# A change to a kernel

A Trainium2 kernel in raw Bass for eight cores. Each change is traced through the code before it is run; then its result is given, and at the end why.

## The inputs

From the reference program:

~~~python
D_MODEL = 1024
BATCH = 16
SEQ = 2048
DEPTH = 2
EPS = 1e-6
POOL_WINDOWS = (2, 4, 8, 16)
POOL_GROUPS = 4
POOL_DH = D_MODEL // 8
POOL_WIDTH = POOL_GROUPS * POOL_DH
CONV_WIDTH = D_MODEL // 2
CONV_K = 3
AB_IN = POOL_WIDTH + 3 * CONV_WIDTH
AB_OUT = POOL_WIDTH + CONV_WIDTH
SGU_CHUNK = 128
SGU_GROUPS = 4
SGU_DH = D_MODEL // 8
SGU_WIDTH = SGU_GROUPS * SGU_DH
SB_HEADS = 8
SB_DH = 64
SB_WIDTH = SB_HEADS * SB_DH
SB_BLOCK = 128
CD_IN = 2 * SGU_WIDTH + 3 * SB_WIDTH
CD_OUT = SGU_WIDTH + SB_WIDTH
D_FF = 4 * D_MODEL
N_AB = (DEPTH + 1) // 2
N_CD = DEPTH // 2
kernel_name = 'hybrid_pool_conv_sgu_stickbreak_trunk'
def setup_inputs(seed: int = 0) -> dict:
    key = jax.random.key(seed)
    ks = jax.random.split(key, 20)
    nrm = jax.random.normal
    f32 = jnp.float32
    res_scale = 1.0 / math.sqrt(2 * DEPTH)
    return {
        'x': nrm(ks[0], (BATCH, SEQ, D_MODEL), f32),
        'mix_norm_g': 1.0 + 0.01 * nrm(ks[1], (DEPTH, D_MODEL), f32),
        'mlp_norm_g': 1.0 + 0.01 * nrm(ks[2], (DEPTH, D_MODEL), f32),
        'ab_w_in': nrm(ks[3], (N_AB, D_MODEL, AB_IN), f32) * D_MODEL ** -0.5,
        'pool_w': nrm(ks[4], (N_AB, POOL_GROUPS, POOL_DH, POOL_DH), f32) * POOL_DH ** -0.5,
        'pool_scale': 1.0 + 0.02 * nrm(ks[5], (N_AB, POOL_GROUPS, POOL_DH), f32),
        'conv_w': nrm(ks[6], (N_AB, CONV_K, CONV_WIDTH), f32) * CONV_K ** -0.5,
        'conv_b': 0.01 * nrm(ks[7], (N_AB, CONV_WIDTH), f32),
        'ab_w_out': nrm(ks[8], (N_AB, AB_OUT, D_MODEL), f32) * AB_OUT ** -0.5 * res_scale,
        'cd_w_in': nrm(ks[9], (N_CD, D_MODEL, CD_IN), f32) * D_MODEL ** -0.5,
        'sgu_norm_g': 1.0 + 0.01 * nrm(ks[10], (N_CD, SGU_WIDTH), f32),
        'sgu_norm_b': 0.01 * nrm(ks[11], (N_CD, SGU_WIDTH), f32),
        'sgu_w': nrm(ks[12], (N_CD, SGU_GROUPS, SGU_CHUNK, SGU_CHUNK), f32) * SGU_CHUNK ** -0.5,
        'sgu_b': 1.0 + 0.01 * nrm(ks[13], (N_CD, SGU_GROUPS, SGU_CHUNK), f32),
        'cd_w_out': nrm(ks[14], (N_CD, CD_OUT, D_MODEL), f32) * CD_OUT ** -0.5 * res_scale,
        'mlp_w1': nrm(ks[15], (DEPTH, D_MODEL, D_FF), f32) * D_MODEL ** -0.5,
        'mlp_w2': nrm(ks[16], (DEPTH, D_FF, D_MODEL), f32) * D_FF ** -0.5 * res_scale,
        'final_norm_g': 1.0 + 0.01 * nrm(ks[17], (D_MODEL,), f32),
    }
~~~

## The kernel

This version passes the check below. Parts that the changes do not touch are left out, as marked.

~~~python
import contextlib
import numpy as np
import concourse.bass as bass
import concourse.mybir as mybir
from concourse.bass_utils import run_bass_kernel_spmd
F32 = mybir.dt.float32
BF16 = mybir.dt.bfloat16
AF = mybir.ActivationFunctionType
ALU = mybir.AluOpType
NCORES = 8
SEQ = 2048
D = 1024
NSEQ = 2
EPS = 1e-6
RING = 16
HT = 1024
NT = 2
NST = 10
NW = 2
NWT = 8
NB1 = 108
NB2 = 72
NBLK = NB1 + NB2
NCF = 128
ZB = (0, 1, 2)
NRMB = (3, 4)
DB = (5, 6, 7)
MIXW = 0.35
AVLAG = 10
def _blk(W, col0):
    return np.ascontiguousarray(
        W[:, col0:col0 + 128].reshape(8, 128, 128).transpose(1, 0, 2)).reshape(128, 1024)
def _mov(W, col0):
    m = np.ascontiguousarray(
        W[:, col0:col0 + 512].reshape(8, 128, 512).transpose(1, 0, 2)).reshape(128, 4, 1024)
    return [np.ascontiguousarray(m[:, i]) for i in range(4)]
def _mlp_blocks(inp, l):
    w1 = inp["mlp_w1"][l]
    w2 = inp["mlp_w2"][l]
    out = []
    for p in range(2):
        for j in range(16):
            out.append(_blk(w1, (p * 16 + j) * 128))
        for c in range(8):
            for q in range(2):
                r0 = p * 2048 + q * 1024
                out.append(_blk(w2[r0:r0 + 1024], c * 128))
    return out
def _prep_weights(inp):
# ... lines 50 to 73 left out
    def col8(v):
        return v.reshape(8, 128).T
# ... lines 76 to 89 left out
    cf = np.concatenate([gv, rc.reshape(128, 64)], axis=1).astype(np.float32)
    cg = np.concatenate([
        np.tile(inp["sgu_norm_g"][0].reshape(1, 512), (128, 1)),
        np.tile(inp["sgu_norm_b"][0].reshape(1, 512), (128, 1)),
        np.tile(inp["sgu_b"][0].reshape(1, 512), (128, 1)),
# ... lines 95 to 101 left out
    tril = np.tile((j <= k).astype(np.float32), (1, 4))
    sg = np.concatenate([wT, tril], axis=1).astype(np.float32)
    return dict(wblk=wblk, cf=cf, cb=cb, sg=sg, cg=cg)
class Port:
    def __init__(self, eng, sem):
        self.eng = eng
        self.sem = sem
        self.seen = {}
    def wait_ge(self, name, v):
        if v > self.seen.get(name, 0):
            self.eng.wait_ge(self.sem[name], v)
            self.seen[name] = v
class Plan:
# ... lines 115 to 119 left out
        self.pend = []
# ... lines 121 to 130 left out
        self.h_in = [[None] * NT for _ in range(8)]
        self.h_out = [[[] for _ in range(NT)] for _ in range(8)]
        self.xn_v = [[("xn", 0)] * 8 for _ in range(NT)]
        self.xn_mm = [0] * NT
# ... lines 135 to 139 left out
        self.mix_mm = [0] * NT
# ... lines 141 to 146 left out
        self.md = {}
# ... lines 148 to 152 left out
    def up(self, name, by=1):
        self.n[name] = self.n.get(name, 0) + by
        return self.n[name]
    def now(self, name):
        return self.n.get(name, 0)
    def put(self, k, **f):
        f["k"] = k
        self.steps.append(f)
        return f
    def later(self, d, fn, key=None):
        self.pend.append((self.tick + d, self.seq, key, fn))
        self.seq += 1
    def _go(self, item):
        self.pend.remove(item)
        item[3]()
    def step(self):
        self.tick += 1
        while True:
            due = [p for p in self.pend if p[0] <= self.tick]
            if not due:
                break
            self._go(min(due, key=lambda p: p[:2]))
    def need(self, key):
        while any(p[2] == key for p in self.pend):
            self._go(min(self.pend, key=lambda p: p[:2]))
    def prefetch(self, upto=None, after=None):
        while self.blk_next < min(self.blk_done + RING, len(self.blk_seq)) and (upto is None or self.blk_next < upto):
            gb = self.blk_next
            if gb == 2:
                self.put("ldcb", after=after)
            slot = gb % RING
            self.slot_use[slot] = self.up(("ring", slot), 16)
            self.put("ldw", slot=slot, b=self.blk_seq[gb], after=after, mm=self.slot_end[slot])
            self.blk_next += 1
    def take(self, n):
        if self.blk_use + n > self.blk_next:
            self.need("ldw")
        gb = self.blk_use
        self.blk_use += n
        assert self.blk_use <= self.blk_next, (self.blk_use, self.blk_next, self.blk_done)
        return [((gb + i) % RING, self.slot_use[(gb + i) % RING]) for i in range(n)]
    def release(self, n=1):
        def go():
            self.blk_done += n
            self.prefetch()
        self.later(2, go, "ldw")
    def open_bank(self):
        b = self.bank_rr
        self.bank_rr = (b + 1) % 3
        return dict(bank=DB[b], free=self.bank_out[b], slot_b=b)
    def dense(self, k, by, of, t, slots, bank=None, half=None, **f):
        b = bank or self.open_bank()
        mm = self.now("mm") + 1 if half == 0 else self.up("mm")
        for sl, _ in slots:
            self.slot_end[sl] = mm
        need = None
        if of == "xn":
            need = list(self.xn_v[t])
            self.xn_mm[t] = mm
        elif of == "mix":
            need = self.mix_v[t][8:16] if half == 1 else self.mix_v[t][0:8]
            self.mix_mm[t] = mm
        g = self.put(k, bank=b["bank"], free=b["free"], of=of, t=t, slots=slots, need=need, mm=mm, half=half, **f)
        if half != 0:
            g["ev"] = self.up(by)
            self.bank_out[b["slot_b"]] = (by, g["ev"])
        return g
    def stile(self):
        i = self.nst
        self.nst = (i + 1) % NST
        return i
    def rtile(self):
        i = self.nfree
        self.nfree = (i + 1) % 3
        return 7 + i
    def setup(self):
        self.put("ones")
        self.up("cst", 1 + NW)
        for c in range(8):
            self.load_x(0, 0, c, 0, ("sp", "act")[c % 2])
            if c == 1:
                self.put("ldcf")
        for gb in range(RING):
            self.prefetch(gb + 1, after=5 if gb < 2 else 7)
        for c in range(8):
            self.load_x(0, 0, c, 1, "sp", wring=5)
        self.put("ldsg")
    def load_cg(self):
        self.up("cg", 16)
        self.put("ldcg", diff=2 * self.unit)
    def setup_late(self):
        self.load_cg()
        self.put("wmt")
        self.wmt_v = self.up("pl")
    def load_x(self, s, f, c, t, eng="sp", wring=None):
        self.h_in[c][t] = (("h", c, t), self.up(("h", c, t), 16))
        self.put("ldx", s=s, f=f, c=c, t=t, eng=eng, wring=wring, out=self.h_out[c][t])
        self.h_out[c][t] = []
    def load_h(self, s, f, c, t):
        self.h_in[c][t] = (("h", c, t), self.up(("h", c, t), 16))
        self.put("ldh", s=s, f=f, c=c, t=t, out=self.h_out[c][t], hs=self.hsp_v[s, f, c, t])
        self.h_out[c][t] = []
    def spill_h(self, s, f, c, t):
        v = self.up(("hs", c, t), 16)
        self.hsp_v[s, f, c, t] = v
        self.put("sph", s=s, f=f, c=c, t=t, dev=self.h_in[c][t])
        self.h_out[c][t] = self.h_out[c][t] + [(("hs", c, t), v)]
    def load_next(self, nxt, c, t):
        if nxt is None:
            return
        kind, s, f = nxt
        if kind == 1:
            self.load_x(s, f, c, t)
        else:
            self.load_h(s, f, c, t)
    def load_mix(self, s, f, t):
        v = self.up(("mx", t), 16)
        self.put("ldm", s=s, f=f, t=t, mm=self.mix_mm[t], cs=self.mix_cs[t], md=[self.md[s, f, c, t] for c in (0, 4, 5, 6, 7)])
        self.mix_v[t][0:8] = [(("mx", t), v)] * 8
    def store_xn(self, t):
        v = self.up(("xs", t), 16)
        self.put("stx", t=t, xn=self.xn_v[t][7])
        self.xn_st[t] = (("xs", t), v)
    def load_xn(self, t):
        v = self.up(("xl", t), 16)
        self.put("ldn", t=t, mm=self.xn_mm[t], xs=self.xn_st[t])
        self.xn_v[t] = [(("xl", t), v)] * 8
    def norm_sum(self, c, t, d=1, lag=2):
        key = ("sum", t)
        if c == 0:
            self.nrm += 1
        m = self.nrm % 2
        def square():
            i = self.nsq % 4
            self.nsq += 1
            one0 = self.sq_end[i]
            self.sq_end[i] = self.up("one_plan")
            sq = self.up("sq")
            self.put("square", c=c, t=t, i=i, h=self.h_in[c][t], one=one0)
            def summ():
                one = self.up("one")
                self.put("sum", c=c, i=i, sq=sq, m=m, free=self.rm_end[m])
                if c == 7:
                    self.put("rms", m=m, one=one, ln=self.up("ln"))
                    self.rms_v = self.up("rms")
                    self.rms_m = m
            self.later(lag, summ, key)
        self.later(d, square, key)
    def norm_apply(self, t, gcol, final=None, nxt=None, every=2, spill=False):
        self.need(("sum", t))
        rms, m = self.rms_v, self.rms_m
        ends = []
        self.rm_end[m] = ends
        def apply(k):
            g = gcol + k
            if final is None:
                v = ("xn", self.up("xn"))
                xs = [e for e in (self.xn_st[t], self.xn_out[t][k]) if e]
                self.put("apply", c=k, t=t, g=g, m=m, rms=rms, mm=self.xn_mm[t], xs=xs)
                self.xn_v[t][k] = v
                self.h_out[k][t] = self.h_out[k][t] + [v]
            else:
                place = "h" if nxt is None or nxt[0] == 1 else ("xn" if k < 4 else "hid")
                v = ("fin", self.up("fin"))
                e = (("out", k, t), self.up(("out", k, t), 16))
                self.put("final", c=k, t=t, g=g, m=m, rms=rms, s=final[0], f=final[1], fin=v[1], place=place,
                         mm=max(self.xn_mm[t], self.mix_mm[t]))
                self.h_out[k][t] = self.h_out[k][t] + [e if place == "h" else v]
                if place == "xn":
                    self.xn_out[t][2 * k] = self.xn_out[t][2 * k + 1] = e
                elif place == "hid":
                    self.hid_out[t][2 * k - 8] = self.hid_out[t][2 * k - 7] = e
            if k == 7:
                ends.append(v)
                if spill:
                    self.store_xn(t)
            if final is not None and place == "h":
                self.later(9 + k // every, lambda: self.load_next(nxt, k, t))
            else:
                self.load_next(nxt, k, t)
        for k in range(8):
            self.later(1 + k // every, (lambda k: (lambda: apply(k)))(k), ("xn", t))
    def out_proj(self, before=None, after=None, order=tuple(range(8))):
        slots = self.take(8)
        for t in range(NT):
            if before is not None:
                before(t)
            for c in range(8):
                g = self.dense("res", "dev", "mix", t, [slots[c]], c=c, order=order, h=self.h_in[c][t])
                self.h_in[c][t] = ("dev", g["ev"])
                self.step()
                self.norm_sum(c, t)
                if t == NT - 1:
                    self.release()
                yield 1
            after(t)
    def mlp(self, gcol, fin, after, reload=False):
        for p in range(2):
            slots = self.take(16)
            for t in range(NT):
                self.need(("xn", t))
                free = self.mix_mm[t]
                cs = self.mix_cs[t]
                for j in range(16):
                    r = self.rtile()
                    by_act = j % 2 == 1
                    g = self.dense("up", "aev", "xn", t, [slots[j]], c=j, r=r, rfree=self.st_end[r], mix=free, cs=cs,
                                   by_act=by_act, pl=self.mixer_pl, ho=self.hid_out[t][j - 8] if j >= 8 else None)
                    self.mix_v[t][j] = v = ("hia", self.up("hia")) if by_act else ("hid", self.up("hid"))
                    self.st_end[r] = [v]
# ... lines 363 to 388 left out
    def mixer0(self, s, f):
        slots = self.take(16)
        for t in range(NT):
# ... lines 392 to 395 left out
            for i in range(4):
# ... lines 397 to 421 left out
                src, tmp = (s1, s2) if g % 2 == 0 else (s2, s1)
                def pooled(a=a, src=src, tmp=tmp, g=g, head=head, vi=vi, pl=pl2, s1=s1, s2=s2, t=t, free=free, cs=cs):
                    pb0 = self.now("pb")
                    pb = self.up("pb", 3 if head else 1)
                    self.put("pooled", a=a, src=src, tmp=tmp, g=g, head=head, vi=vi, pl=pl, pb=pb0, mm=self.vb_end[vi])
                    for x in (a, s1, s2):
                        self.st_end[x] = [("pb", pb), ("pl", pl)]
                    def poolmm():
                        m = self.dense("pm", "aev", "pb", t, [], vi=vi, g=g, pb=pb, mix=free, cs=cs)
                        self.vb_end[vi] = m["mm"]
                        self.mix_v[t][g] = ("aev", m["ev"])
                    self.later(5, poolmm, ("m0", t))
# ... lines 434 to 445 left out
        self.mixer_pl = self.now("pl")
    def d1a(self, s, f, first, nxt, spill):
        if first:
            for t in range(NT):
# ... lines 450 to 459 left out
        yield from self.out_proj(before=lambda t: self.need(("m0", t)), after=lambda t: self.later(3, lambda: self.norm_apply(t, 8), ("xn", t)),
                                 order=(4, 3, 5, 2, 6, 1, 7, 0))
        def fin(c, t):
            self.norm_sum(c, t)
            self.spill_h(s, f, c, t)
        def after(t):
            self.later(3, lambda: self.norm_apply(t, 16, nxt=nxt, spill=spill), ("xn", t))
            if spill:
                self.load_mix(nxt[1], nxt[2], t)
        yield from self.mlp(8, fin, after)
    def p1(self, s, f, nxt, loaded=False):
        uv = [[0] * 4 for _ in range(NT)]
        vnb_v = [0] * 4
        def sgu(n, st, vi):
            t = n // 4
            g = self.dense("sg", "dev", "vnb", t, [], n=n, st=st, vi=vi, pl=vnb_v[vi], u=max(uv[t]), wmt=self.wmt_v, cg=cg)
            sg = self.up("sg")
            self.vb_end[vi] = g["mm"]
            self.st_end[st] = [("sg", sg)]
            if n % 4 == 3:
                v = self.up(("cs", t), 16)
                self.mix_cs[t] = v
                self.put("stc", s=s, f=f, t=t, sg=sg)
                self.md[s, f, 0, t] = (("cs", t), v)
# ... lines 484 to 494 left out
            def norm2():
                vn = self.up("vn")
                p0 = self.now("pl")
                vnb_v[vi] = self.up("pl", 2)
                self.put("norm2", st=st, vi=vi, pw=pw, vn=vn, pl=p0, mm=self.vb_end[vi], cg=cg)
# ... lines 500 to 550 left out
        if nxt[0] == 1:
            self.later(2, lambda: self.norm_apply(1, 0), ("xn", 1))
    def d2(self, s, f, nxt, then):
        yield from self.out_proj(after=lambda t: self.later(3, lambda: self.norm_apply(t, 24), ("xn", t)))
        def fin(c, t):
            self.norm_sum(c, t)
        def after(t):
            self.later(3, lambda: self.norm_apply(t, 32, final=(s, f), nxt=nxt), ("xn", t))
            if then is not None:
                self.need("att" if t == 1 else "none")
                self.load_mix(then[0], then[1], t)
        yield from self.mlp(24, fin, after, reload=nxt is not None and nxt[0] == 1)
        if nxt is None:
            self.need(("xn", 0))
            self.need(("xn", 1))
    def attention(self, s, f):
        units = []
# ... lines 568 to 576 left out
        def slot(k):
# ... lines 578 to 582 left out
            if x["first"]:
                L = ck + 1
# ... lines 585 to 594 left out
            def scan():
                self.put("scan", qfree=qfree, gone=gone, **x)
            def diff():
                self.put("diff", **x)
            def turn():
                slot = n % NWT
                x["tr"] = self.up(("tr", slot), 16)
                if self.w_end[slot] is None:
                    self.w_own[slot]["av"]()
                self.put("turn", av=self.w_end[slot], **x)
                self.w_end[slot] = None
                self.w_own[slot] = chain
            def av():
                if not chain["u"]:
                    return
                vv = max(self.V_v[0:x["qb"] + 1])
                g = self.dense("av", "aev", "wt", t, [], chain=list(chain["u"]), a=a, qb=x["qb"], i=x["i"], vv=vv)
                self.av_mm = g["mm"]
                for y in chain["u"]:
                    self.w_end[y["n"] % NWT] = g["mm"]
                if x["i"] == 3:
                    v = self.up(("ds", a, t), 16)
                    self.put("std", s=s, f=f, a=a, t=t, aev=g["ev"])
                    self.md[s, f, 4 + a, t] = (("ds", a, t), v)
                chain["u"] = []
            self.later(1, scan, "att")
            self.later(2, diff, "att")
            self.later(3, turn, "att")
            if k == len(units) - 1:
                self.later(5, self.load_cg, "att")
            if x["last"]:
                chain["av"] = av
                self.later(AVLAG, av, "att")
                state["chain"] = dict(u=[], av=None)
            assert nkb
        return len(units), slot
    def make(self):
        A, B = 0, 1
# ... lines 633 to 636 left out
        def window(gens, total, att):
            n, done, k = 0, 0, 0
            if att is not None:
                n, slot = self.attention(*att)
            for gen in gens:
                for w in gen:
                    done += w
                    while k < n and k < n * done / total:
                        slot(k)
                        k += 1
            assert k == n, (k, n, done)
            self.need("att")
        d1w, d2w = 32 * MIXW + 144, 144
        window([self.d1a(A, 0, True, (1, A, 1), False), self.p1(A, 0, (1, A, 1), False)], 1, None)
        window([self.d1a(A, 1, False, (1, B, 0), False)], d1w - AVLAG - 5, (A, 0))
        window([self.p1(A, 1, (1, B, 0), False)], 1, None)
        window([self.d1a(B, 0, False, (2, A, 0), True), self.d2(A, 0, (1, B, 1), None)], d1w + d2w - AVLAG - 5, (A, 1))
        window([self.p1(B, 0, (1, B, 1), True)], 1, None)
        window([self.d1a(B, 1, False, (2, A, 1), False)], d1w - AVLAG - 5, (B, 0))
        window([self.p1(B, 1, (2, A, 1), False)], 1, None)
        window([self.d2(A, 1, (2, B, 0), (B, 0)), self.d2(B, 0, (2, B, 1), (B, 1))], 2 * d2w - AVLAG - 15, (B, 1))
        window([self.d2(B, 1, None, None)], 1, None)
        assert self.blk_use == len(self.blk_seq), (self.blk_use, len(self.blk_seq))
        return self
class Builder:
    def __init__(self):
        nc = self.nc = bass.Bass("TRN2", target_bir_lowering=False)
        self.xT = nc.dram_tensor("xT", [NSEQ, D, SEQ], F32, kind="ExternalInput").ap()
        self.wblk = nc.dram_tensor("wblk", [NBLK, 128, 1024], F32, kind="ExternalInput").ap()
        self.cf_d = nc.dram_tensor("cf", [128, NCF], F32, kind="ExternalInput").ap()
        self.cb_d = nc.dram_tensor("cb", [128, 1024], F32, kind="ExternalInput").ap()
        self.sg_d = nc.dram_tensor("sg", [128, 1024], F32, kind="ExternalInput").ap()
        self.cg_d = nc.dram_tensor("cg", [128, 1536], F32, kind="ExternalInput").ap()
        self.oT = nc.dram_tensor("oT", [NSEQ, D, SEQ], F32, kind="ExternalOutput").ap()
        self.hsp = nc.dram_tensor("hsp", [NSEQ, 2, 128, 8, HT], F32, kind="Internal").ap()
        self.mixd = nc.dram_tensor("mixd", [NSEQ, 2, 128, 8, HT], BF16, kind="Internal").ap()
        self.xnd = nc.dram_tensor("xnd", [128, 8, HT], BF16, kind="Internal").ap()
# ... lines 674 to 677 left out
    def sb(self, name, shape, dt, off=None):
        n = 1
        for s in shape[1:]:
            n *= s
        nbytes = n * (4 if dt == F32 else 2)
        nbytes = (nbytes + 31) // 32 * 32
        if off is None:
            off = self.off
            self.off += nbytes
            assert self.off <= self.lim, (name, self.off)
        return self.nc.alloc_sbuf_tensor_at(name, list(shape), dt, offset=off)
    def _alloc(self):
        nc = self.nc
        sb = self.sb
        self.hT = sb("hT", [128, 8, HT], F32)
        xn_off = self.off
        self.xn = sb("xn", [128, 8, HT], BF16)
        self.xnf = sb("xnf", [128, 8, HT // 2], F32, off=xn_off)
        hid_off = self.off
        self.hid = sb("hid", [128, 16, HT], BF16)
# ... lines 698 to 703 left out
        self.cf = sb("cfs", [128, NCF], F32)
# ... lines 705 to 709 left out
        self.st = [sb("st%d" % i, [128, 528], F32, off=free_half + 2112 * i) for i in range(7)]
# ... lines 711 to 721 left out
        ps = [nc.alloc_psum_tensor("ps%d" % i, [128, 1024], F32) for i in range(4)]
        self.bank = [ps[i // 2][:, (i % 2) * 512:(i % 2) * 512 + 512] for i in range(8)]
    def final_tile(self, w):
        c, t = w["c"], w["t"]
        if w["place"] == "h":
            return self.hT[:, c, t * 512:(t + 1) * 512].rearrange("p (a b) -> p a b", a=2)
        if w["place"] == "xn":
            return self.xnf[:, 2 * c:2 * c + 2, t * 256:(t + 1) * 256]
        return self.hidf[:, 2 * c:2 * c + 2, t * 256:(t + 1) * 256]
    def tensor(self, eng, sem):
        P = Port(eng, sem)
        bank, wring, xn, hid = self.bank, self.wring, self.xn, self.hid
        P.wait_ge("cst", 1)
        for w in self.plan.steps:
            k = w["k"]
            if k in ("xb", "gc", "a", "gb", "res", "up", "down", "u", "q", "kk"):
# ... lines 738 to 746 left out
                for i, c in enumerate(order):
                    P.wait_ge(*w["need"][c])
                    ins = eng.matmul(out, lhsT=wring[:, slot, c * 128:(c + 1) * 128], rhs=src[:, c0 + c, ts],
                                     start=(i == 0 and half != 1), stop=(i == 7 and half != 0))
                if half != 0:
                    ins.then_inc(sem["mm"], 1)
            elif k in ("v", "V"):
# ... lines 754 to 757 left out
                for c in range(8):
                    slot, v = w["slots"][c // 2]
                    P.wait_ge(("ring", slot), v)
                    P.wait_ge(*w["need"][c])
                    ins = eng.matmul(out, lhsT=xn[:, c, ns], rhs=wring[:, slot, (c % 2) * 512:(c % 2) * 512 + 512],
                                     start=(c == 0), stop=(c == 7))
                ins.then_inc(sem["mm"], 1)
# ... lines 765 to 770 left out
                           start=True, stop=True).then_inc(sem["mm"], 1)
            elif k == "sg":
                P.wait_ge(*w["free"])
                P.wait_ge("pl", max(w["pl"], w["wmt"]))
                out, vnb = bank[w["bank"]], self.vb[w["vi"]]
                for g in range(4):
# ... lines 777 to 779 left out
                ins.then_inc(sem["mm"], 1)
# ... lines 781 to 788 left out
            elif k == "z":
                n, a, width = w["n"], w["a"], w["w"]
                qs = slice((w["qb"] % 8) * 128, (w["qb"] % 8 + 1) * 128)
                ks = slice(w["ck"] * 512, w["ck"] * 512 + width)
                P.wait_ge("aev", max(w["qv"], w["kv"]))
                for h in range(2):
                    m = 2 * n + h
# ... lines 796 to 800 left out
            elif k == "av":
# ... lines 802 to 806 left out
                for x in chain:
                    nkb = x["w"] // 128
                    for kb in range(nkb):
                        b = x["ck"] * 4 + kb
                        rows = 127 if b == w["qb"] else 128
                        for h in range(2):
                            ins = eng.matmul(out[h * 64:(h + 1) * 64, 0:128],
                                             lhsT=self.V[0:rows, b, a * 128 + h * 64:a * 128 + (h + 1) * 64],
                                             rhs=self.WT[x["n"] % NWT][0:rows, h * nkb + kb, :],
                                             start=(x["first"] and kb == 0), stop=(x["last"] and kb == nkb - 1),
                                             skip_group_check=True)
                ins.then_inc(sem["mm"], 1)
    def scalar(self, eng, sem):
        P = Port(eng, sem)
        bank, st, hid, cf = self.bank, self.st, self.hid, self.cf
        def clear(ends):
            for e in ends or ():
                P.wait_ge(*e)
        for w in self.plan.steps:
            k = w["k"]
            if k == "ldx" and w["eng"] == "act":
                c, t = w["c"], w["t"]
                tok = w["f"] * HT + t * 512
                eng.dma_start(out=self.hT[:, c, t * 512:(t + 1) * 512],
                              in_=self.xT[w["s"], c * 128:(c + 1) * 128, tok:tok + 512]).then_inc(sem["h", c, t], 16)
            elif k == "xb":
                clear(w["rfree"])
                P.wait_ge("mm", w["mm"])
                eng.activation(out=st[w["xb"]][:, 0:512], in_=bank[w["bank"]], func=AF.Copy).then_inc(sem["aev"], 1)
            elif k == "a":
                clear(w["rfree"])
                P.wait_ge("mm", w["mm"])
                eng.activation(out=st[w["a"]][:, 16:528], in_=bank[w["bank"]], func=AF.Copy).then_inc(sem["aev"], 1)
            elif k == "pm":
                g, t = w["g"], w["t"]
                P.wait_ge("mm", max(w["mm"], w["mix"]))
                P.wait_ge(("cs", t), w["cs"])
                eng.activation(out=hid[:, g, t * 512:(t + 1) * 512], in_=bank[w["bank"]], func=AF.Copy,
                               scale=cf[:, 40 + g:41 + g]).then_inc(sem["aev"], 1)
            elif k == "up":
                r, t = st[w["r"]], w["t"]
                clear(w["rfree"])
                P.wait_ge("mm", w["mm"])
                eng.activation(out=r[:, 0:512], in_=bank[w["bank"]], func=AF.Relu).then_inc(sem["aev"], 1)
                if w["by_act"]:
                    P.wait_ge("pl", w["pl"])
                    P.wait_ge(("cs", t), w["cs"])
                    if w["ho"]:
                        P.wait_ge(*w["ho"])
# ... lines 856 to 858 left out
            elif k == "u":
                c, t = w["c"], w["t"]
                P.wait_ge("mm", max(w["mm"], w["mix"]))
                P.wait_ge(("cs", t), w["cs"])
                eng.activation(out=hid[:, c, t * 512:(t + 1) * 512], in_=bank[w["bank"]], func=AF.Gelu).then_inc(sem["aev"], 1)
            elif k == "q":
                a, t = w["a"], w["t"]
# ... lines 866 to 869 left out
            elif k == "kk":
                P.wait_ge("mm", max(w["mm"], w["avmm"]))
                P.wait_ge("pl", w["wmt"])
                eng.activation(out=self.kT[:, w["a"], w["tq"] * 512:(w["tq"] + 1) * 512], in_=bank[w["bank"]],
                               func=AF.Copy).then_inc(sem["aev"], 1)
            elif k == "V":
                P.wait_ge("mm", max(w["mm"], w["avmm"]))
                eng.activation(out=self.V[:, w["row"], :], in_=bank[w["bank"]], func=AF.Copy).then_inc(sem["aev"], 1)
            elif k == "v":
                clear(w["rfree"])
                P.wait_ge("mm", w["mm"])
                eng.activation(out=st[w["st"]][:, 0:512], in_=bank[w["bank"]], func=AF.Gelu).then_inc(sem["aev"], 1)
            elif k == "av":
                a, qs = w["a"], slice((w["qb"] % 8) * 128, (w["qb"] % 8 + 1) * 128)
                P.wait_ge("mm", w["mm"])
                eng.activation(out=self.qT[:, a, qs], in_=bank[w["bank"]][:, 0:128], func=AF.Copy).then_inc(sem["aev"], 1)
            elif k == "std":
                a, t = w["a"], w["t"]
                ts = slice(t * 512, (t + 1) * 512)
                P.wait_ge("aev", w["aev"])
                eng.dma_start(out=self.mixd[w["s"], w["f"], :, 4 + a, ts], in_=self.qT[:, a, ts]).then_inc(sem["ds", a, t], 16)
            elif k == "square":
                c, t = w["c"], w["t"]
                P.wait_ge(*w["h"])
                P.wait_ge("one", w["one"])
                eng.activation(out=self.sq[w["i"]][:], in_=self.hT[:, c, t * 512:(t + 1) * 512],
                               func=AF.Square).then_inc(sem["sq"], 1)
            elif k == "rms":
                root = bank[NRMB[w["m"]]]
                P.wait_ge("one", w["one"])
                P.wait_ge("cf", 16)
                eng.activation(out=root, in_=root, func=AF.Ln, scale=1.0 / D, bias=cf[:, 60:61]).then_inc(sem["ln"], 1)
                P.wait_ge("ln", w["ln"])
                eng.activation(out=root, in_=root, func=AF.Exp, scale=-0.5).then_inc(sem["rms"], 1)
            elif k == "z":
                for h in range(2):
# ... lines 906 to 909 left out
    def vector(self, eng, sem):
        P = Port(eng, sem)
        bank, st, hid, cf, hT, st6 = self.bank, self.st, self.hid, self.cf, self.hT, self.st6
        past = self.cb[:, 512:1024]
        def clear(ends):
            for e in ends or ():
                P.wait_ge(*e)
        for w in self.plan.steps:
# ... lines 918 to 922 left out
            elif k == "gc":
# ... lines 924 to 929 left out
                P.wait_ge("aev", w["aev"])
                P.wait_ge("cf", 16)
                eng.tensor_tensor(out=u[:, 2:514], in0=bank[w["bank"]], in1=y[:, 0:512], op=ALU.mult).then_inc(sem["dev"], 1)
                P.wait_ge("dev", w["ev"])
                eng.tensor_scalar(out=y[:, 0:512], in0=u[:, 2:514], scalar1=w2, scalar2=bb, op0=ALU.mult,
                                  op1=ALU.add).then_inc(sem["cnv"], 1)
# ... lines 936 to 957 left out
            elif k == "gb":
                i, t = w["i"], w["t"]
                P.wait_ge("mm", max(w["mm"], w["mix"]))
                P.wait_ge(("cs", t), w["cs"])
                P.wait_ge("cnv", w["cnv"])
                eng.tensor_tensor(out=hid[:, 4 + i, t * 512:(t + 1) * 512], in0=bank[w["bank"]], in1=st[w["xb"]][:, 0:512],
                                  op=ALU.mult).then_inc(sem["dev"], 1)
            elif k == "res" or (k == "down" and w["half"] == 1):
                h = hT[:, w["c"], w["t"] * 512:(w["t"] + 1) * 512]
                P.wait_ge("mm", w["mm"])
                P.wait_ge(*w["h"])
                eng.tensor_tensor(out=h, in0=bank[w["bank"]], in1=h, op=ALU.add).then_inc(sem["dev"], 1)
            elif k == "up" and not w["by_act"]:
                r, t = st[w["r"]], w["t"]
                P.wait_ge("mm", w["mix"])
                P.wait_ge("pl", w["pl"])
                P.wait_ge(("cs", t), w["cs"])
                if w["ho"]:
                    P.wait_ge(*w["ho"])
                P.wait_ge("aev", w["ev"])
                eng.tensor_tensor(out=hid[:, w["c"], t * 512:(t + 1) * 512], in0=r[:, 0:512], in1=r[:, 0:512],
                                  op=ALU.mult).then_inc(sem["hid"], 1)
            elif k == "apply":
                c, ts = w["c"], slice(w["t"] * 512, (w["t"] + 1) * 512)
                P.wait_ge("rms", w["rms"])
                P.wait_ge("mm", w["mm"])
                for e in w["xs"]:
# ... lines 985 to 987 left out
            elif k == "final":
                c, t = w["c"], w["t"]
                P.wait_ge("rms", w["rms"])
                if w["place"] != "h":
                    P.wait_ge("mm", w["mm"])
                x = hT[:, c, t * 512:(t + 1) * 512].rearrange("p (a b) -> p a b", a=2)
                root = bank[NRMB[w["m"]]].rearrange("p (a b) -> p a b", a=2)
                eng.scalar_tensor_tensor(out=self.final_tile(w), in0=x, scalar=cf[:, w["g"]:w["g"] + 1],
                                         in1=root, op0=ALU.mult, op1=ALU.mult).then_inc(sem["fin"], 1)
            elif k == "v":
                vt, vi, b = st[w["st"]], w["vi"], w["bn"]
# ... lines 999 to 1011 left out
            elif k == "sg":
# ... lines 1013 to 1015 left out
                eng.tensor_tensor(out=vt[:, 0:512], in0=bank[w["bank"]], in1=self.cg[:, 1024:1536],
                                  op=ALU.add).then_inc(sem["dev"], 1)
                P.wait_ge("dev", w["ev"])
                P.wait_ge("aev", w["u"])
                eng.tensor_tensor(out=hid[:, 0:4, ns], in0=vt[:, 0:512].rearrange("p (g t) -> p g t", g=4),
                                  in1=hid[:, 0:4, ns], op=ALU.mult).then_inc(sem["sg"], 1)
            elif k == "scan":
                q, width = w["q"] * 512, w["w"]
# ... lines 1024 to 1027 left out
                for h in range(2):
                    m = 2 * w["n"] + h
                    Q = self.Q[h]
# ... lines 1031 to 1036 left out
                    eng.tensor_tensor_scan(out=Q[:, q:q + width][:, ::-1], data0=bank[ZB[m % 3]][:, 0:width][:, ::-1],
                                           data1=seen[:, ::-1] if w["first"] else seen, initial=start, op0=ALU.mult,
                                           op1=ALU.max).then_inc(sem["scan"], 1)
    def gpsimd(self, eng, sem):
        P = Port(eng, sem)
        st, cf, st6 = self.st, self.cf, self.st6
        def clear(ends):
            for e in ends or ():
                P.wait_ge(*e)
        for w in self.plan.steps:
# ... lines 1047 to 1069 left out
            elif k == "gc":
                P.wait_ge("dev", w["ev"])
                P.wait_ge("pl", w["pl"] - 1)
                eng.tensor_copy(out=self.hc[:, w["i"], :], in_=st[w["u"]][:, 512:514]).then_inc(sem["pl"], 1)
            elif k == "a":
                a, g, p = st[w["a"]], w["g"], w["pl"]
# ... lines 1076 to 1090 left out
            elif k == "v":
                vi = w["vi"]
                P.wait_ge("bn", w["bn"] + 3)
                P.wait_ge("cf", 16)
                eng.tensor_tensor(out=st6[:, vi, 7:8], in0=st6[:, vi, 7:8], in1=cf[:, 61:62],
                                  op=ALU.pow).then_inc(sem["pl"], 1)
# ... lines 1097 to 1105 left out
            elif k == "diff":
                n, q, width = w["n"], w["q"] * 512, w["w"]
                W = self.W[n % NW]
                wide = width - 1 if w["first"] else width
                if n >= NW:
                    P.wait_ge(("tr", (n - NW) % NWT), 16 * ((n - NW) // NWT + 1))
                else:
                    P.wait_ge("cst", 1 + NW)
                for h in range(2):
                    Q = self.Q[h]
                    P.wait_ge("scan", 2 * n + h + 1)
                    eng.tensor_tensor(out=W[:, h * width:h * width + wide], in0=Q[:, q + 1:q + 1 + wide], in1=Q[:, q:q + wide],
                                      op=ALU.subtract).then_inc(sem["diff"], 1)
    def sync(self, eng, sem):
        P = Port(eng, sem)
        hT, hid = self.hT, self.hid
        for w in self.plan.steps:
            k = w["k"]
            if k == "ldcf":
                eng.dma_start(out=self.cf[:], in_=self.cf_d).then_inc(sem["cf"], 16)
            elif k == "ldsg":
                eng.dma_start(out=self.sgst[:], in_=self.sg_d).then_inc(sem["sgst"], 16)
            elif k == "ldcg":
                P.wait_ge("diff", w["diff"])
                eng.dma_start(out=self.cg[:], in_=self.cg_d).then_inc(sem["cg"], 16)
            elif k == "ldx" and w["eng"] == "sp":
                c, t = w["c"], w["t"]
                tok = w["f"] * HT + t * 512
                if w["wring"] is not None:
                    P.wait_ge(("ring", w["wring"]), 16)
                for e in w["out"]:
                    P.wait_ge(*e)
                eng.dma_start(out=hT[:, c, t * 512:(t + 1) * 512],
                              in_=self.xT[w["s"], c * 128:(c + 1) * 128, tok:tok + 512]).then_inc(sem["h", c, t], 16)
            elif k == "ldh":
                c, t = w["c"], w["t"]
                ts = slice(t * 512, (t + 1) * 512)
                for e in w["out"]:
                    P.wait_ge(*e)
                P.wait_ge(("hs", c, t), w["hs"])
                eng.dma_start(out=hT[:, c, ts], in_=self.hsp[w["s"], w["f"], :, c, ts]).then_inc(sem["h", c, t], 16)
            elif k == "sph":
                c, t = w["c"], w["t"]
                ts = slice(t * 512, (t + 1) * 512)
                P.wait_ge(*w["dev"])
                eng.dma_start(out=self.hsp[w["s"], w["f"], :, c, ts], in_=hT[:, c, ts]).then_inc(sem["hs", c, t], 16)
            elif k == "stx":
                ts = slice(w["t"] * 512, (w["t"] + 1) * 512)
                P.wait_ge(*w["xn"])
                eng.dma_start(out=self.xnd[:, :, ts], in_=self.xn[:, :, ts]).then_inc(sem["xs", w["t"]], 16)
            elif k == "ldn":
                ts = slice(w["t"] * 512, (w["t"] + 1) * 512)
                P.wait_ge("mm", w["mm"])
                P.wait_ge(*w["xs"])
                eng.dma_start(out=self.xn[:, :, ts], in_=self.xnd[:, :, ts]).then_inc(sem["xl", w["t"]], 16)
            elif k == "ldm":
                t = w["t"]
                ts = slice(t * 512, (t + 1) * 512)
                P.wait_ge("mm", w["mm"])
                P.wait_ge(("cs", t), w["cs"])
                for e in w["md"]:
                    P.wait_ge(*e)
                eng.dma_start(out=hid[:, 0:8, ts], in_=self.mixd[w["s"], w["f"], :, :, ts]).then_inc(sem["mx", t], 16)
            elif k == "stc":
                t = w["t"]
                ts = slice(t * 512, (t + 1) * 512)
                P.wait_ge("sg", w["sg"])
                eng.dma_start(out=self.mixd[w["s"], w["f"], :, 0:4, ts], in_=hid[:, 0:4, ts]).then_inc(sem["cs", t], 16)
            elif k == "turn":
                n, width = w["n"], w["w"]
                P.wait_ge("diff", 2 * n + 2)
                P.wait_ge("mm", w["av"])
                eng.dma_start_transpose(out=self.WT[n % NWT][:, 0:2 * width // 128, :],
                                        in_=self.W[n % NW][:, 0:2 * width]).then_inc(sem["tr", n % NWT], 16)
            elif k == "final":
                c, t = w["c"], w["t"]
                tok = w["f"] * HT + t * 512
                P.wait_ge("fin", w["fin"])
                eng.dma_start(out=self.oT[w["s"], c * 128:(c + 1) * 128, tok:tok + 512].rearrange("p (a b) -> p a b", a=2),
                              in_=self.final_tile(w)).then_inc(sem["out", c, t], 16)
        for c in range(8):
            for t in range(NT):
                P.wait_ge(("out", c, t), self.plan.now(("out", c, t)))
    def build(self):
        nc = self.nc
        names = ["cst", "mm", "one", "z", "aev", "sq", "ln", "rms", "keep", "dev", "hid", "hia", "xn", "fin", "scan", "diff",
                 "cnv", "pb", "bn", "vn", "sg", "pl", "cb", "cf", "cg", "sgst"]
        names += [("ring", i) for i in range(RING)] + [("tr", i) for i in range(NWT)]
        names += [(x, c, t) for x in ("h", "hs", "out") for c in range(8) for t in range(NT)]
        names += [(x, t) for x in ("mx", "cs", "xs", "xl") for t in range(NT)]
        names += [("ds", a, t) for a in range(4) for t in range(NT)]
        with contextlib.ExitStack() as es:
            sem = {n: es.enter_context(nc.semaphore("s_" + "_".join(str(x) for x in (n if isinstance(n, tuple) else (n,)))))
                   for n in names}
            block = es.enter_context(nc.Block())
            block.tensor(lambda e: self.tensor(e, sem))
            block.scalar(lambda e: self.scalar(e, sem))
            block.vector(lambda e: self.vector(e, sem))
            block.gpsimd(lambda e: self.gpsimd(e, sem))
            block.sync(lambda e: self.sync(e, sem))
        return nc
_CACHE = {}
# ... lines 1208 to 1215 left out
        xs = np.ascontiguousarray(x[c * NSEQ:(c + 1) * NSEQ].transpose(0, 2, 1))
# ... lines 1217 to 1225 left out
~~~

## The check

Each version is built for the chip and then run in the instruction-level simulator with its race detector on. The run must end, and the outputs must be finite and agree with the reference within bounds. A version can fail by a data race, a semaphore race, a deadlock, NaN or inf, wrong values, a read of memory that it has not written, or a refusal by the build. The simulator fills memory that was never written with NaN and refuses most reads of bytes that still belong to an earlier tile.

## Change 1, to the kernel above

~~~diff
--- before.py
+++ after.py
@@ -255,23 +255,27 @@
     def spill_h(self, s, f, c, t):
         v = self.up(("hs", c, t), 16)
         self.hsp_v[s, f, c, t] = v
-        self.put("sph", s=s, f=f, c=c, t=t, dev=self.h_in[c][t])
+        dev = self.h_in[c][t]
+        self.later(3, lambda: self.put("sph", s=s, f=f, c=c, t=t, dev=dev), ("ld", c, t))
         self.h_out[c][t] = self.h_out[c][t] + [(("hs", c, t), v)]
     def load_next(self, nxt, c, t):
         if nxt is None:
             return
         kind, s, f = nxt
         if kind == 1:
-            self.load_x(s, f, c, t)
+            self.load_x(s, f, c, t, "act")
         else:
             self.load_h(s, f, c, t)
     def load_mix(self, s, f, t):
+        self.later(4, lambda: self._load_mix(s, f, t), ("mx", t))
+    def _load_mix(self, s, f, t):
         v = self.up(("mx", t), 16)
         self.put("ldm", s=s, f=f, t=t, mm=self.mix_mm[t], cs=self.mix_cs[t], md=[self.md[s, f, c, t] for c in (0, 4, 5, 6, 7)])
         self.mix_v[t][0:8] = [(("mx", t), v)] * 8
     def store_xn(self, t):
         v = self.up(("xs", t), 16)
-        self.put("stx", t=t, xn=self.xn_v[t][7])
+        xn = self.xn_v[t][7]
+        self.later(3, lambda: self.put("stx", t=t, xn=xn))
         self.xn_st[t] = (("xs", t), v)
     def load_xn(self, t):
         v = self.up(("xl", t), 16)
@@ -282,6 +286,7 @@
         if c == 0:
             self.nrm += 1
         m = self.nrm % 2
+        self.need(("ld", c, t))
         def square():
             i = self.nsq % 4
             self.nsq += 1
@@ -315,8 +320,9 @@
                 place = "h" if nxt is None or nxt[0] == 1 else ("xn" if k < 4 else "hid")
                 v = ("fin", self.up("fin"))
                 e = (("out", k, t), self.up(("out", k, t), 16))
-                self.put("final", c=k, t=t, g=g, m=m, rms=rms, s=final[0], f=final[1], fin=v[1], place=place,
-                         mm=max(self.xn_mm[t], self.mix_mm[t]))
+                w = self.put("final", c=k, t=t, g=g, m=m, rms=rms, s=final[0], f=final[1], fin=v[1], place=place,
+                             mm=max(self.xn_mm[t], self.mix_mm[t]))
+                self.later(2, lambda: self.put("store", c=k, t=t, s=w["s"], f=w["f"], fin=w["fin"], place=place), ("ld", k, t))
                 self.h_out[k][t] = self.h_out[k][t] + [e if place == "h" else v]
                 if place == "xn":
                     self.xn_out[t][2 * k] = self.xn_out[t][2 * k + 1] = e
@@ -326,10 +332,8 @@
                 ends.append(v)
                 if spill:
                     self.store_xn(t)
-            if final is not None and place == "h":
-                self.later(9 + k // every, lambda: self.load_next(nxt, k, t))
-            else:
-                self.load_next(nxt, k, t)
+            late = 9 + k // every if final is not None and place == "h" else 3
+            self.later(late, lambda: self.load_next(nxt, k, t), ("ld", k, t))
         for k in range(8):
             self.later(1 + k // every, (lambda k: (lambda: apply(k)))(k), ("xn", t))
     def out_proj(self, before=None, after=None, order=tuple(range(8))):
@@ -337,7 +341,9 @@
         for t in range(NT):
             if before is not None:
                 before(t)
+            self.need(("mx", t))
             for c in range(8):
+                self.need(("ld", c, t))
                 g = self.dense("res", "dev", "mix", t, [slots[c]], c=c, order=order, h=self.h_in[c][t])
                 self.h_in[c][t] = ("dev", g["ev"])
                 self.step()
@@ -818,7 +824,7 @@
                 ins.then_inc(sem["mm"], 1)
     def scalar(self, eng, sem):
         P = Port(eng, sem)
-        bank, st, hid, cf = self.bank, self.st, self.hid, self.cf
+        bank, st, hid, hT, cf = self.bank, self.st, self.hid, self.hT, self.cf
         def clear(ends):
             for e in ends or ():
                 P.wait_ge(*e)
@@ -826,6 +832,8 @@
             k = w["k"]
             if k == "ldx" and w["eng"] == "act":
                 c, t = w["c"], w["t"]
+                for e in w["out"]:
+                    P.wait_ge(*e)
                 tok = w["f"] * HT + t * 512
                 eng.dma_start(out=self.hT[:, c, t * 512:(t + 1) * 512],
                               in_=self.xT[w["s"], c * 128:(c + 1) * 128, tok:tok + 512]).then_inc(sem["h", c, t], 16)
@@ -883,6 +891,46 @@
                 a, qs = w["a"], slice((w["qb"] % 8) * 128, (w["qb"] % 8 + 1) * 128)
                 P.wait_ge("mm", w["mm"])
                 eng.activation(out=self.qT[:, a, qs], in_=bank[w["bank"]][:, 0:128], func=AF.Copy).then_inc(sem["aev"], 1)
+            elif k == "ldh":
+                c, t = w["c"], w["t"]
+                ts = slice(t * 512, (t + 1) * 512)
+                for e in w["out"]:
+                    P.wait_ge(*e)
+                P.wait_ge(("hs", c, t), w["hs"])
+                eng.dma_start(out=hT[:, c, ts], in_=self.hsp[w["s"], w["f"], :, c, ts]).then_inc(sem["h", c, t], 16)
+            elif k == "sph":
+                c, t = w["c"], w["t"]
+                ts = slice(t * 512, (t + 1) * 512)
+                P.wait_ge(*w["dev"])
+                eng.dma_start(out=self.hsp[w["s"], w["f"], :, c, ts], in_=hT[:, c, ts]).then_inc(sem["hs", c, t], 16)
+            elif k == "stx":
+                ts = slice(w["t"] * 512, (w["t"] + 1) * 512)
+                P.wait_ge(*w["xn"])
+                eng.dma_start(out=self.xnd[:, :, ts], in_=self.xn[:, :, ts]).then_inc(sem["xs", w["t"]], 16)
+            elif k == "ldn":
+                ts = slice(w["t"] * 512, (w["t"] + 1) * 512)
+                P.wait_ge("mm", w["mm"])
+                P.wait_ge(*w["xs"])
+                eng.dma_start(out=self.xn[:, :, ts], in_=self.xnd[:, :, ts]).then_inc(sem["xl", w["t"]], 16)
+            elif k == "ldm":
+                t = w["t"]
+                ts = slice(t * 512, (t + 1) * 512)
+                P.wait_ge("mm", w["mm"])
+                P.wait_ge(("cs", t), w["cs"])
+                for e in w["md"]:
+                    P.wait_ge(*e)
+                eng.dma_start(out=hid[:, 0:8, ts], in_=self.mixd[w["s"], w["f"], :, :, ts]).then_inc(sem["mx", t], 16)
+            elif k == "stc":
+                t = w["t"]
+                ts = slice(t * 512, (t + 1) * 512)
+                P.wait_ge("sg", w["sg"])
+                eng.dma_start(out=self.mixd[w["s"], w["f"], :, 0:4, ts], in_=hid[:, 0:4, ts]).then_inc(sem["cs", t], 16)
+            elif k == "store":
+                c, t = w["c"], w["t"]
+                tok = w["f"] * HT + t * 512
+                P.wait_ge("fin", w["fin"])
+                eng.dma_start(out=self.oT[w["s"], c * 128:(c + 1) * 128, tok:tok + 512].rearrange("p (a b) -> p a b", a=2),
+                              in_=self.final_tile(w)).then_inc(sem["out", c, t], 16)
             elif k == "std":
                 a, t = w["a"], w["t"]
                 ts = slice(t * 512, (t + 1) * 512)
@@ -1118,7 +1166,7 @@
                                       op=ALU.subtract).then_inc(sem["diff"], 1)
     def sync(self, eng, sem):
         P = Port(eng, sem)
-        hT, hid = self.hT, self.hid
+        hT = self.hT
         for w in self.plan.steps:
             k = w["k"]
             if k == "ldcf":
@@ -1137,52 +1185,12 @@
                     P.wait_ge(*e)
                 eng.dma_start(out=hT[:, c, t * 512:(t + 1) * 512],
                               in_=self.xT[w["s"], c * 128:(c + 1) * 128, tok:tok + 512]).then_inc(sem["h", c, t], 16)
-            elif k == "ldh":
-                c, t = w["c"], w["t"]
-                ts = slice(t * 512, (t + 1) * 512)
-                for e in w["out"]:
-                    P.wait_ge(*e)
-                P.wait_ge(("hs", c, t), w["hs"])
-                eng.dma_start(out=hT[:, c, ts], in_=self.hsp[w["s"], w["f"], :, c, ts]).then_inc(sem["h", c, t], 16)
-            elif k == "sph":
-                c, t = w["c"], w["t"]
-                ts = slice(t * 512, (t + 1) * 512)
-                P.wait_ge(*w["dev"])
-                eng.dma_start(out=self.hsp[w["s"], w["f"], :, c, ts], in_=hT[:, c, ts]).then_inc(sem["hs", c, t], 16)
-            elif k == "stx":
-                ts = slice(w["t"] * 512, (w["t"] + 1) * 512)
-                P.wait_ge(*w["xn"])
-                eng.dma_start(out=self.xnd[:, :, ts], in_=self.xn[:, :, ts]).then_inc(sem["xs", w["t"]], 16)
-            elif k == "ldn":
-                ts = slice(w["t"] * 512, (w["t"] + 1) * 512)
-                P.wait_ge("mm", w["mm"])
-                P.wait_ge(*w["xs"])
-                eng.dma_start(out=self.xn[:, :, ts], in_=self.xnd[:, :, ts]).then_inc(sem["xl", w["t"]], 16)
-            elif k == "ldm":
-                t = w["t"]
-                ts = slice(t * 512, (t + 1) * 512)
-                P.wait_ge("mm", w["mm"])
-                P.wait_ge(("cs", t), w["cs"])
-                for e in w["md"]:
-                    P.wait_ge(*e)
-                eng.dma_start(out=hid[:, 0:8, ts], in_=self.mixd[w["s"], w["f"], :, :, ts]).then_inc(sem["mx", t], 16)
-            elif k == "stc":
-                t = w["t"]
-                ts = slice(t * 512, (t + 1) * 512)
-                P.wait_ge("sg", w["sg"])
-                eng.dma_start(out=self.mixd[w["s"], w["f"], :, 0:4, ts], in_=hid[:, 0:4, ts]).then_inc(sem["cs", t], 16)
             elif k == "turn":
                 n, width = w["n"], w["w"]
                 P.wait_ge("diff", 2 * n + 2)
                 P.wait_ge("mm", w["av"])
                 eng.dma_start_transpose(out=self.WT[n % NWT][:, 0:2 * width // 128, :],
                                         in_=self.W[n % NW][:, 0:2 * width]).then_inc(sem["tr", n % NWT], 16)
-            elif k == "final":
-                c, t = w["c"], w["t"]
-                tok = w["f"] * HT + t * 512
-                P.wait_ge("fin", w["fin"])
-                eng.dma_start(out=self.oT[w["s"], c * 128:(c + 1) * 128, tok:tok + 512].rearrange("p (a b) -> p a b", a=2),
-                              in_=self.final_tile(w)).then_inc(sem["out", c, t], 16)
         for c in range(8):
             for t in range(NT):
                 P.wait_ge(("out", c, t), self.plan.now(("out", c, t)))
~~~

### Trace

1. Diff, in order.
 - `spill_h`: captures `dev`; the "sph" step (hT → hsp, sem ("hs",c,t)) is delayed 3 ticks under key ("ld",c,t).
 - `load_next`: `load_x` now gets eng "act"; both load kinds will issue from ScalarE's queue.
 - `load_mix`: delayed 4 ticks under ("mx",t); the body becomes `_load_mix` (hid rows 0-7, sem ("mx",t)).
 - `store_xn`: "stx" (xn → xnd, sem ("xs",t)) delayed 3 ticks, no key.
 - `norm_sum`: adds `self.need(("ld", c, t))`.
 - `apply`, final branch: "final" stays for the vector engine; a new step "store", delayed 2 ticks under ("ld",k,t), carries the output DMA (oT, sem ("out",k,t)).
 - `apply`, tail: every `load_next` delayed 3 ticks, or 9+k//every as before, now keyed.
 - `out_proj`: needs ("mx",t) once per t and ("ld",c,t) per c.
 - `scalar`: `hT` local; "ldx" waits `w["out"]`; ldh, sph, stx, ldn, ldm, stc, store added.
 - `sync`: the same blocks removed, "final" included; the tail wait over all ("out",c,t) remains.

2. Do the moved blocks lose waits? Each "ldh", "sph", "stx", "ldn", "ldm", "stc" body in `scalar` repeats its waits: `for e in w["out"]`, ("hs",c,t), `w["dev"]`, `w["xn"]`, mm/xs, mm/cs/md, "sg". "ldx" on act gains `for e in w["out"]: P.wait_ge(*e)`. In setup `out` is empty for the first loads. "store" repeats `P.wait_ge("fin", w["fin"])`. None is lost. ScalarE may issue HWDGE DMAs by the Trainium skill's DMA page, so the operands are legal there.

3. Are the closures bound correctly? `apply(k)` receives k as a parameter, so `lambda: self.put("store", c=k, ...)` sees its own k, `w` and `place`. `final_tile` needs "c", "t", "place": all three are passed. `dev` and `xn` in the other two are locals of their call. Closed.

4. Can a load overtake its spill or store in the plan? For place "h", apply k at tick T puts "store" at T+2 and the load at T+9+k//2. For "xn"/"hid" the load is at T+3. `need` and `step` both run pending items by `p[:2]`, tick first, so store precedes load, even when flushed early. The spill is added at fin time with +3. The load that waits on it comes from `norm_apply`, itself delayed 3 after the last fin and then 1+k//2, then 3 more. So on ScalarE "sph" stands before "ldh", and the self-wait on ("hs",c,t) can be met.

5. Is the residual read with the new `h_in`? `load_next` sets `h_in[c][t]` only when it runs. `out_proj` calls `self.need(("ld", c, t))` before `h=self.h_in[c][t]`, and `norm_sum` needs it before scheduling `square`. Both printed readers are covered. The down projection's reader is among left-out mlp lines; out_proj always comes before it in the same pass.

6. Delayed `_load_mix`: `mix_mm[t]`, `mix_cs[t]` and md are now read 4 ticks later. The next reader of `mix_v[t][0:8]` is `dense("res", ..., "mix", ...)`, after `need(("mx", t))`. The concurrent "final" with place "hid" covers rows 2c..2c+1 for c = 4..7, that is 8..15, disjoint from `hid[:, 0:8, ts]`, on the hidf layout that `hid_out[t][2 * k - 8]` implies. No clash appears there. "stx" without a key depends only on ticks; its reader "ldn" is called from left-out lines, so its distance is not judged.

7. Now the end of the plan: does every delayed "store" get put? The last window runs `d2(B, 1, None, None)`, whose tail is `if nxt is None: self.need(("xn", 0)); self.need(("xn", 1))`. In the old code the "final" step was put inside `apply`, which carries key ("xn",t), so these calls sufficed for the DMA too. "store" has key ("ld",k,t), which neither call names.

8. Run that tail by hand. Let the tick be T at `need(("xn", 1))`; `need` never advances it. The delayed `norm_apply(1, 32, final=...)` runs and queues applies with `every=2`: k = 0,1 at T+1; 2,3 at T+2; 4,5 at T+3; 6,7 at T+4.
 - a0, a1 run; they queue s0, s1 at T+2, sequence numbers after all the applies.
 - a2, a3 (T+2, lower seq) run, then s0, s1, s2, s3 (T+2).
 - a4 (T+3) runs and queues s4 at T+2; s4 is now the minimum and runs. a5, s5 likewise.
 - a6 (T+4) runs, s6 at T+2 runs because a7 still holds the key.
 - a7 runs, queues s7 at T+2. Now `any(p[2] == key ...)` is false and the loop ends with s7 pending.

9. Does anything flush s7 afterwards? In `window`, after the generator ends come `assert k == n` and `self.need("att")`. att is None there, and the earlier windows already emptied "att" with their own `need`, so it runs nothing. `make` then asserts `blk_use` and returns. No `step()` follows. The left-out mlp lines run before the need calls, so could they have ticked past the whole apply sequence? `after(1)` comes after the final down work, and the need calls exist precisely because applies are still pending; it would take over eight extra steps after `after`, against the pattern of `out_proj`, where none follows. The left-out lines of make stand before `window`.

10. Consequence in numbers. `apply(7)` already ran `self.up(("out", k, t), 16)`. Output tile (7,1) is finalized for (A,0), (A,1), (B,0), (B,1): the count is 64. The three earlier stores are put, because more of the plan follows each of those passes. ScalarE issues 3 DMAs, 48. `sync` ends with `P.wait_ge(("out", c, t), self.plan.now(("out", c, t)))`, waiting for 64 at (7,1). Nothing else increments that semaphore, so SyncE waits for ever. The same loss leaves that oT slice unwritten, but the run does not end to compare it.

11. Remaining place: t=0 of the last pass. Its applies were queued a full half of the down phase earlier, so ticks run their stores; leftovers sort before a7 in the `need` above. Only (7,1) is stranded.

12. Weighing: the waits carried over hold and no unordered access is seen in the printed lines. The stranded "store" is certain on every schedule, leaving a semaphore at 48 against a wait for 64. The forecast is a hang at the tail of the sync stream.

Verdict before the run: it deadlocks (chance of passing: 5 in 100).

### Result

The version deadlocked.

~~~text
DeadlockException: Deadlock detected!
simulate(): machine quiescent with 5 timeline(s) still parked — deadlock:
  Core 0: SP is stuck at I-34105 (EventSemaphore): s_out_7_1 (Sem197) is 48 and must be >= 64. Everything found on this core that adds to it has run; ACT I-24541 (DMACopy, kernel.py:932) is the last in program order.
  Core 0: ACT is stuck at I-34112 (EventSemaphore, just after kernel.py:932): barrier_Pool_Activation_PE_DVE_SP_release (Sem97) is 0 and must be >= 1. PL I-34121 (EventSemaphore) would add 4, but comes 1 instruction after I-34120, where PL is stuck.
  Core 0: DVE is stuck at I-34116 (EventSemaphore, just after kernel.py:1043): barrier_Pool_Activation_PE_DVE_SP_release (Sem97) is 0 and must be >= 1. PL I-34121 (EventSemaphore) would add 4, but comes 1 instruction after I-34120, where PL is stuck.
  Core 0: PL is stuck at I-34120 (EventSemaphore, just after kernel.py:1103): barrier_Pool_Activation_PE_DVE_SP_gather (Sem96) is 3 and must be >= 4. SP I-34117 (Drain) would add 1, but comes 2 instructions after I-34105, where SP is stuck.
  Core 0: PE is stuck at I-34114 (EventSemaphore, just after kernel.py:793): barrier_Pool_Activation_PE_DVE_SP_release (Sem97) is 0 and must be >= 1. PL I-34121 (EventSemaphore) would add 4, but comes 1 instruction after I-34120, where PL is stuck.
~~~

## Trying a fix

Steps 7 to 10 found this fault. The message's SP wait has `s_out_7_1` at 48 against 64: three stores of tile (7,1) issued, the fourth still in `pend`. The end of `d2` must also need the ("ld", c, t) keys, for every tile, after its "xn" needs.

~~~diff
--- before.py
+++ after.py
@@ -570,4 +570,7 @@
             self.need(("xn", 0))
             self.need(("xn", 1))
+            for c in range(8):
+                for t in range(NT):
+                    self.need(("ld", c, t))
     def attention(self, s, f):
         units = []
~~~

After the last applies, every item keyed ("ld", c, t) runs, so the fourth "store" of (7,1) is put and the count reaches 64. The late `load_next` items run too, but return at once because `nxt` is None. No count or byte is added, and each store keeps its wait on "fin". The old run parked only at the tail, so the plan's earlier waits can be met. What is left is a race or wrong values that the hang hid. Chance of passing: 90 in 100.

The patched version failed with a semaphore race.

~~~text
SemaphoreRace: The program ends on core 0 but no engine of the core is ordered after these semaphore increments. Wait for each on core 0 before the program ends (a plain Pool drain also waits for Pool's own DMAs):
  semaphore $124 s_cg: SP (I-34091) (incremented it to 80)
~~~

### A second try, on top of the first

The first fault is gone: the run now reaches the program's end, where a second fault shows. The message names `s_cg`, incremented to 80 by SP. `load_cg` adds 16 once in `setup_late` and once after each of the four attention windows, 80 in all. The printed norm and "sg" work that uses `cg` belongs to `p1`, and no `p1` follows the window with attention (B, 1), so nothing reads or waits for the fifth load. Before the change SP also issued the last output stores after that load, and the tail waited for them, which likely ordered it. The change moved those stores to ScalarE, so no awaited SP DMA follows. SP must wait for the planned "cg" total. The tail of `sync` does this beside the "out" waits, without touching the reloads.

~~~diff
--- before.py
+++ after.py
@@ -1198,4 +1198,5 @@
             for t in range(NT):
                 P.wait_ge(("out", c, t), self.plan.now(("out", c, t)))
+        P.wait_ge("cg", self.plan.now("cg"))
     def build(self):
         nc = self.nc
~~~

The added wait asks for 80, exactly what the five "ldcg" steps supply, and the message shows that the fifth increment happens, so it cannot hang. It puts SP after that increment before the program ends. The message lists no other semaphore at the end, and `tr` and `ring` counts are consumed by TensorE. The remaining risk is wrong values in the final comparison, which neither earlier run reached; the order of the data moves looks kept. Chance of passing: 92 in 100.

The patched version passed the check.

The run confirms both patches together; nothing was run on a chip. The needs at the end of `d2` put the missing DMA, and the wait on `cg` orders the last increment, so both faults are cured, with every moved DMA still on ScalarE. SP now waits for a load that nothing reads. Keying "store" with ("xn", t) would be another place for the first mend. That TensorE waits on `tr` rests on left-out lines; the printed wait is in `gpsimd`. The reload of `cg` is queued five ticks after the last unit of an attention, so it is planned inside each attention window and not after it; the count of 80 is unchanged.

## Why change 1 failed

Two rules from the code decide the case. `need` flushes only until its own key is gone, so an item that the last keyed item queues under another key can be left behind. The original put "final" inside `apply`, under key ("xn", t), and `sync` issued the DMA from that same step, so the two `need` calls sufficed.

The second rule is the check's, shown by the second run: some engine must be ordered after every DMA's increment before the program ends. Moving a queue's last awaited DMA can uncover an older one on it. By the Trainium skill's DMA page, a semaphore increment is a strongly ordered write that lands after the earlier writes of its DMA engine, which is how a later store on SP likely covered the reload.

A chip would be harmed by the first fault too: the tail wait is never met and one slice of oT is not written (not run).

The trace in hindsight. The forecast of a hang was right, and steps 7 to 10 decided it. Two side remarks are loose. Step 5's "both printed readers" misses a third, `spill_h`, which is covered because `fin` calls `norm_sum` first. Step 6's "depends only on ticks" is too narrow, because a `need` for another key can also run the unkeyed "stx".

Step 9's claim that no tick follows, and step 11's that only (7,1) is stranded, rested on left-out mlp lines. The first message settles both: `sync` waits c by c and t by t, (7,1) is the last of these waits, and SP is stuck there, so the fifteen earlier ones were met. Step 6's open distance between "stx" and "ldn" produced no reported fault, and the patched version passed.

The second fault was hidden by the hang. Step 2 compared the waits inside the moved blocks, and they were kept. It did not ask what the moved stores had done for the DMAs that stay on SP, among them the last "ldcg".

To carry over. When a planner counts a semaphore increment at once but postpones the step that issues it, check that the end of the plan flushes the queue, or needs that step's own key, before the final wait uses the count. When DMAs move to another queue, check also that some engine is still ordered after every DMA left on the old queue before the program ends.
